# A change to a kernel

A Trainium2 kernel in Tile. Each change is traced through the code before it is run; then its result is given, and at the end why.

## The inputs

From the reference program:

~~~python
D_MODEL = 1024
BATCH = 1
SEQ = 512
DEPTH = 2
N_EVEN = (DEPTH + 1) // 2
N_ODD = DEPTH // 2
D_FF = 2816
POOL_WINDOWS = (2, 4, 8, 16)
POOL_GROUPS = len(POOL_WINDOWS)
POOL_DIM = D_MODEL // 2
POOL_GROUP_DIM = POOL_DIM // POOL_GROUPS
MLA_HEADS = 8
QK_NOPE_DIM = D_MODEL // 16
QK_ROPE_DIM = D_MODEL // 32
QK_HEAD_DIM = QK_NOPE_DIM + QK_ROPE_DIM
V_HEAD_DIM = D_MODEL // 16
Q_LORA_RANK = 3 * D_MODEL // 8
KV_LORA_RANK = D_MODEL // 4
ROPE_THETA = 10000.0
Q_BLOCK = 128
MIX_IN_EVEN = POOL_DIM + Q_LORA_RANK + KV_LORA_RANK + QK_ROPE_DIM
MIX_OUT_EVEN = POOL_DIM + MLA_HEADS * V_HEAD_DIM
CONV_DIM = D_MODEL
CONV_WIDTH = 3
NORM_EPS = 1e-6
DEPTH_2 = 1
MIX_WIDTH = D_MODEL
FNET_WIDTH = MIX_WIDTH // 2
FNET_GROUPS = 4
FNET_GROUP_DIM = FNET_WIDTH // FNET_GROUPS
HEAD_DIM = 64
N_Q_HEADS = (MIX_WIDTH - FNET_WIDTH) // HEAD_DIM
N_KV_HEADS = 2
GQA_GROUP = N_Q_HEADS // N_KV_HEADS
ATTN_WIDTH = N_Q_HEADS * HEAD_DIM
KV_WIDTH = N_KV_HEADS * HEAD_DIM
GRID_W = 64
def setup_inputs(seed=0):
    out = dict(first_inputs(seed))
    for name, value in second_inputs(seed + 1).items():
        if name != "x":
            out[name + "_2"] = value
    return out
def setup_inputs(seed=0):
    import zlib
    import numpy as np
    out = dict(_drawn_inputs(seed))
    spreads = {}
    factors = {'a_q_a_norm': 8.0,
     'a_kv_a_norm': 5.697,
     'a_q_head_norm': 8.0,
     'a_k_head_norm': 8.0,
     'ffn1_norm_2': 4.35,
     'mix_norm_2': 3.957,
     'fnet_b_2': 29.45,
     'q_norm_2': 8.0,
     'k_norm_2': 8.0,
     'ffn2_norm_2': 4.732}
    for name, (base, spread) in spreads.items():
        noise = np.random.default_rng([zlib.crc32(name.encode()), seed]).standard_normal(out[name].shape)
        drawn = base * np.exp(spread * noise) if base else spread * noise
        out[name] = __import__('jax').numpy.asarray(drawn.astype(out[name].dtype))
    for name, factor in factors.items():
        out[name] = (out[name] * factor).astype(out[name].dtype)
    return out
~~~

## The kernel

This version passes the check below. Parts that the changes do not touch are left out, as marked.

~~~python
import heapq
import itertools
from contextlib import ExitStack
import numpy as np
import concourse.bacc as bacc
import concourse.bass as bass
import concourse.tile as tile
from concourse import mybir
from concourse.bass_utils import run_bass_kernel_spmd
F32 = mybir.dt.float32
F32R = mybir.dt.float32r
AF = mybir.ActivationFunctionType
ALU = mybir.AluOpType
AX = mybir.AxisListType
PSUM = bass.MemoryType.PSUM
P = 128
S = 512
D = 1024
KD = D // P
EPS = 1e-6
THETA = 10000.0
NEG = -3.0e38
UNIT = 1032
V_NORM = 0
V_QA = 80
V_KVA = 83
V_QN = 85
V_KN = 86
V_QR = 87
V_QS = 88
V_KR = 89
V_PS = 90
V_CW = 94
V_FB = 118
V_Q2 = 122
V_K2 = 123
V_N = 124
T_COS, T_SIN, T_C2, T_S2, T_MASK = range(5)
WIDE = 16 + S
S_ONE = 0
S_ALL = 128
S_TWO = 192
S_FOUR = 256
S_FOLD = 320
S_BACK = 448
S_ROPE = 960
S_N = 1216
ROWS = 32
def _pack(w):
    k, m = w.shape
    return w.reshape(k // P, P, m // P, P).transpose(2, 1, 0, 3).reshape(m // P, P, k)
def _cols(v):
    return v.reshape(-1, P).T
def _ffn(gate, up, down):
    f = gate.shape[1]
    nf = f // P
    full = nf * P
    gu = np.stack([_pack(gate[:, :full]), _pack(up[:, :full])], 1)
    out = {"gu": gu}
    if f > full:
        mixed = np.concatenate([gate[:, full:], up[:, full:]], 1)
        out["gx"] = _pack(mixed)[0]
        down = np.concatenate([down, down[full:]], 0)
    out["wd"] = _pack(down)
    return out
def _halves(w):
    return np.stack(
        [_pack(w[h * 512 : h * 512 + 512]).reshape(4, 2, P, 512).transpose(0, 2, 1, 3).reshape(4, P, 1024) for h in range(2)]
    )
def _swap(a):
    n = a.shape[-1] // 2
    return np.concatenate([a[..., n:], a[..., :n]], -1)
def _constants():
# ... lines 74 to 81 left out
    row, col = np.repeat(np.arange(8, dtype=f32), 64), np.tile(np.arange(64, dtype=f32), 8)
# ... lines 83 to 98 left out
    s[:64, S_FOLD : S_FOLD + P] = np.tile(np.eye(32, dtype=f32), (2, 4))
# ... lines 100 to 107 left out
    dch = (np.concatenate([np.cos(ch), np.sin(ch)], 1) / 256.0).astype(f32)
# ... lines 109 to 111 left out
def layout(i):
# ... lines 113 to 121 left out
    v[:, V_QN], v[:, V_KN] = np.tile(qh[:64], 2), np.tile(kh[:64], 2)
    v[:, V_QR], v[:, V_QS] = np.tile(qh[64:], 4), np.tile(_swap(qh[64:]), 4)
    v[:, V_KR] = np.tile(np.concatenate([kh[64:], _swap(kh[64:])]), 2)
# ... lines 125 to 153 left out
    w = i["w_in_2"]
    o["b_in"] = _pack(np.concatenate([w[:, 1024:1280], w[:, 512:1024], w[:, :512]], 1))
    o["b_fw"] = i["fnet_w_2"].transpose(1, 0, 2).reshape(P, 512)
    o["b_out"] = _halves(i["w_out_2"])
    return {k: np.ascontiguousarray(a) for k, a in o.items()}
class Net:
    def __init__(self, tc, ctx, t, out, dbg=None):
        self.tc, self.nc, self.t, self.out, self.dbg = tc, tc.nc, t, out, dbg or {}
        nc = self.nc
        self.cp = ctx.enter_context(tc.tile_pool(name="cp", bufs=1))
        self.raws = ctx.enter_context(tc.tile_pool(name="raws", bufs=3))
        self.wts = ctx.enter_context(tc.tile_pool(name="wts", bufs=4))
        self.slabs = ctx.enter_context(tc.tile_pool(name="slabs", bufs=64))
        self.tiny = ctx.enter_context(tc.tile_pool(name="tiny", bufs=8))
        self.ps = ctx.enter_context(tc.tile_pool(name="ps", bufs=8, space=PSUM))
        self.x = [self.cp.tile([P, S], F32, tag=f"x{k}", name=f"x{k}") for k in range(KD)]
        self.vec = self.cp.tile([P, V_N], F32, tag="vec", name="vec")
        self.pe, self.queue, self.count = 0.0, [], itertools.count()
        self.order, self.raw, self.ready, self.loaded, self.used = [], [], [], 0, 0
        self.eps = self.cp.tile([P, 1], F32, tag="eps", name="eps")
        nc.vector.memset(self.eps, EPS)
    def mm(self, out, w, x, start, stop):
        self.nc.tensor.matmul(out, w, x, start=start, stop=stop)
        self.pe += x.free_size() / 2400.0
    def after(self, us, f):
        heapq.heappush(self.queue, (self.pe + us, next(self.count), f))
    def tick(self, everything=False):
        while self.queue and (everything or self.queue[0][0] <= self.pe):
            heapq.heappop(self.queue)[-1]()
    def wide(self, dt=F32, name="s"):
        return self.slabs.tile([P, WIDE], dt, tag="s", name=name)
    def slab(self, dt=F32, name="s"):
        return self.wide(dt, name)[:, :S]
    def bank(self, name="b"):
        return self.ps.tile([P, S], F32, tag="b", name=name)[:, :]
    def table(self, k):
        o = self.slab(name="table")
        self.nc.sync.dma_start(o, self.t["tables"][k])
        return o
    def v(self, i, a=0, b=P):
        return self.vec[a:b, i : i + 1]
    def order_ffn(self, name):
        gu, nk = self.t[name + "gu"], self.t[name + "wd"].shape[2] // P
        keys = [(name + "gu", f, e) for f in range(gu.shape[0]) for e in range(2)]
        keys += [(name + "gx",)] * (name + "gx" in self.t)
        return keys + [(name + "wd", d, slice(None), slice(k * P, min(k + 8, nk) * P)) for d in range(KD) for k in range(0, nk, 8)]
    def order_a(self):
        keys = [("a_in", m) for m in range(7)] + [("a_kup",), ("a_in", 7)]
        keys += [("a_in", 8), ("a_qup", 4), ("a_qup", 6), ("a_in", 9), ("a_qup", 5), ("a_qup", 7)]
        keys += [("a_vup",)] + [("a_qup", m) for m in range(4)] + [("a_pool",)]
        return keys + [("a_out", h, u) for h in range(2) for u in range(4)]
    def order_b(self):
        keys = [("b_in", m) for m in range(6)] + [("b_fw",), ("dch",)]
        keys += [("b_in", m) for m in range(6, 10)] + [("dsq", 0), ("dsq", 1)]
        return keys + [("b_out", h, u) for h in range(2) for u in range(4)]
    def order_c(self):
        return [("c_in", c, e) for c in range(8) for e in range(3)] + [("c_out", m) for m in range(KD)]
    def load(self):
        if len(self.order) > self.loaded:
            key = self.order[self.loaded]
            src = self.t[key[0]][key[1:]] if key[1:] else self.t[key[0]]
            r = self.raws.tile([P, UNIT], F32, tag="r", name="r")
            self.nc.sync.dma_start(r[:, : src.shape[-1]], src)
            self.raw.append((r, src.shape[-1]))
            self.loaded += 1
    def prepare(self):
        if self.raw:
            r, n = self.raw.pop(0)
            w = self.wts.tile([P, 2, UNIT], F32R, tag="w", name="w")
            self.nc.scalar.activation(w[:, 0, :n], r[:, :n], AF.Copy)
            self.nc.vector.tensor_tensor(w[:, 1, :n], r[:, :n], w[:, 0, :n].bitcast(F32), op=ALU.subtract)
            self.ready.append(w)
            self.load()
    def weight(self, key):
        assert key == self.order[self.used], (key, self.order[self.used])
        self.used += 1
        self.top_up()
        return self.ready.pop(0)
    def top_up(self):
        while self.raw and len(self.ready) < 3:
            self.prepare()
    def parts(self, src, hi, lo, scale=None):
        if scale is None:
            self.nc.scalar.activation(hi, src, AF.Copy)
            self.nc.vector.tensor_tensor(lo, src, hi.bitcast(F32), op=ALU.subtract)
        else:
            self.nc.scalar.activation(hi, src, AF.Copy, scale=scale)
            self.nc.vector.scalar_tensor_tensor(lo, src, scale, hi.bitcast(F32), op0=ALU.mult, op1=ALU.subtract)
    def split(self, src, scale=None):
        hi, lo = self.slab(F32R, "hi"), self.slab(F32R, "lo")
        self.parts(src, hi[:, :], lo[:, :], scale)
        return hi, lo
    def mm3(self, out, w, col, x, first, last):
        a, b = w[:, 0, col : col + P], w[:, 1, col : col + P]
        self.mm(out, a, x[0], first, False)
        self.mm(out, a, x[1], False, False)
        self.mm(out, b, x[0], False, last)
    def linear(self, src, xs):
        w = self.weight(src)
        p = self.bank()
        for k, x in enumerate(xs):
            self.mm3(p, w, k * P, x, k == 0, k == len(xs) - 1)
            self.tick()
        return p
    def rsqrt(self, m, n):
        nc = self.nc
        s, y, a, t, r = (self.slab(name=k) for k in ("rs", "ry", "ra", "rt", "rr"))
        nc.scalar.activation(s, m, AF.Sqrt, bias=self.eps, scale=1.0 / n)
        nc.vector.tensor_scalar(a, m, -0.5 / n, -0.5 * EPS, op0=ALU.mult, op1=ALU.add)
        nc.vector.reciprocal(y, s)
        nc.vector.tensor_tensor(t, y, y, op=ALU.mult)
        nc.vector.tensor_tensor(t, t, a, op=ALU.mult)
        nc.vector.scalar_tensor_tensor(r, t, 1.5, y, op0=ALU.add, op1=ALU.mult)
        return r
    def begin_norm(self, n):
        self.gain, self.acc, self.xg = V_NORM + 8 * n, None, []
    def x_ready(self, k, operand=True):
        if operand:
            self.xg.append(self.split(self.x[k], self.v(self.gain + k)))
        self.x_square(k)
    def x_square(self, k):
        nc, x = self.nc, self.x[k]
        if self.acc is None:
            self.acc = self.slab(name="acc")
            nc.scalar.activation(self.acc, x, AF.Square)
        else:
            q = self.slab(name="sq")
            nc.scalar.activation(q, x, AF.Square)
            nc.gpsimd.tensor_tensor(self.acc, self.acc, q, op=ALU.add)
    def end_norm(self):
        self.tick(True)
        self.acc = self.split(self.acc)
        p = self.bank("tot")
        for e in range(2):
            self.mm(p, self.sel[:, S_ONE : S_ONE + P], self.acc[e], e == 0, e == 1)
        return self.rsqrt(p, D)
    def debug(self, name):
        if name in self.dbg:
            for k in range(KD):
                self.nc.sync.dma_start(self.dbg[name][k], self.x[k])
    def ffn(self, name, norm, last=False):
        nc, t = self.nc, self.t
        nf = t[name + "gu"].shape[0]
        xg = self.xg
        r = None
        hs = []
        for f in range(nf):
            pg = self.linear((name + "gu", f, 0), xg)
            if r is None:
                r = self.end_norm()
            pu = self.linear((name + "gu", f, 1), xg)
            hs.append(self.split(self.gated(pg, pu, r, 0, P)))
        tail = None
        if name + "gx" in t:
            p = self.linear((name + "gx",), xg)
            h = self.gated(p, p, r, 64, 64)
            tail = self.slab(F32R, "tail")
            self.parts(h[:64, :], tail[:64, :], tail[64:, :])
        self.begin_norm(norm)
        nk = nf + (tail is not None)
        for d in range(KD):
            p = self.bank()
            for k0 in range(0, nk, 8):
                n = min(8, nk - k0)
                w = self.weight((name + "wd", d, slice(None), slice(k0 * P, (k0 + n) * P)))
                for k in range(k0, k0 + n):
                    if k < nf:
                        self.mm3(p, w, (k - k0) * P, hs[k], k == 0, k == nk - 1)
                    else:
                        for part in range(2):
                            nc.tensor.matmul(p, w[:, part, (k - k0) * P : (k - k0 + 1) * P], tail, start=False, stop=part == 1)
            nc.vector.scalar_tensor_tensor(self.x[d], p, 0.5, self.x[d], op0=ALU.mult, op1=ALU.add)
            self.x_ready(d, not last)
    def gated(self, pg, pu, r, up, rows):
        nc = self.nc
        a, s, u, h = (self.slab(name=k) for k in "asuh")
        nc.vector.tensor_tensor(a[:rows], pg[:rows], r[:rows], op=ALU.mult)
        nc.scalar.activation(s[:rows], a[:rows], AF.Silu)
        nc.gpsimd.tensor_tensor(u[:rows], s[:rows], r[:rows], op=ALU.mult)
        nc.vector.tensor_tensor(h[:rows], pu[up : up + rows], u[:rows], op=ALU.mult)
        return h
    def out_units(self, src, xs, last):
        for u in range(4):
            held = []
            for j in range(2):
                def unit(u=u, j=j, held=held):
                    if j == 0:
                        held.append(self.weight(src + (u,)))
                    m = 2 * u + j
                    p = self.bank()
                    for k in range(4):
                        self.mm3(p, held[0], (4 * j + k) * P, xs[k], k == 0, k == 3)
                    self.nc.vector.tensor_tensor(self.x[m], p, self.x[m], op=ALU.add)
                    if last:
                        self.x_ready(m)
                yield unit
    def constants(self):
        nc, t = self.nc, self.t
        self.ident = self.cp.tile([P, P], F32, tag="id", name="ident")
        self.cnt = self.cp.tile([P, 64], F32, tag="cnt", name="cnt")
        nc.sync.dma_start(self.ident, t["ident"])
        nc.sync.dma_start(self.cnt, t["cnt"])
    def selectors(self):
        nc, t = self.nc, self.t
        self.sel = self.cp.tile([P, S_N], F32R, tag="sel", name="sel")
        for a in range(0, S_N, S):
            b = min(S_N, a + S)
            r = self.slab(name="sels")
            nc.sync.dma_start(r[:, : b - a], t["sels"][:, a:b])
            nc.vector.tensor_copy(self.sel[:, a:b], r[:, : b - a])
    def squares(self, acc, src):
        q = self.slab(name="sq")
        self.nc.scalar.activation(q, src, AF.Square)
        if acc is None:
            return q
        self.nc.gpsimd.tensor_tensor(acc, acc, q, op=ALU.add)
        return acc
    def stat(self, p, src, sel, row, first=False, last=False):
        w = self.sel[:, sel + 31 - row : sel + 31 - row + ROWS]
        for e in range(2):
            self.mm(p[:ROWS], w, src[e], first and e == 0, last and e == 1)
    def by_token(self, p, then):
        nc = self.nc
        z = self.slab(name="rows")
        nc.scalar.activation(z[:ROWS], p[:ROWS], AF.Copy)
        def turn():
            q = self.bank("tok")
            for j in range(4):
                nc.tensor.transpose(q[:, j * ROWS : (j + 1) * ROWS], z[:ROWS, j * P : (j + 1) * P], self.ident[:ROWS, :ROWS])
            o = self.small("tok")
            nc.vector.tensor_copy(o, q[:, : 4 * ROWS].rearrange("p (j e) -> p j e", j=4))
            then(o)
        self.after(1.5, turn)
    def small(self, name):
        return self.tiny.tile([P, 4, ROWS], F32, tag="tok", name=name, bufs=12)
    def small_rsqrt(self, v, n):
        nc = self.nc
        s, y, a, r = (self.small(k)[:, :, :n] for k in ("s", "y", "a", "r"))
        v = v[:, :, :n]
        nc.scalar.activation(s, v, AF.Sqrt)
        nc.vector.reciprocal(y, s)
        nc.vector.scalar_tensor_tensor(a, y, -0.5, y, op0=ALU.mult, op1=ALU.mult)
        nc.vector.tensor_tensor(a, a, v, op=ALU.mult)
        nc.vector.scalar_tensor_tensor(r, a, 1.5, y, op0=ALU.add, op1=ALU.mult)
        return r
    def mean(self, out, src, n):
        self.nc.vector.tensor_scalar(out, src, 1.0 / n, EPS, op0=ALU.mult, op1=ALU.add)
    def to_rows(self, src, n, then):
        def turn():
            p = self.bank("rows")
            for j in range(4):
                self.nc.tensor.transpose(p[:n, j * P : (j + 1) * P], src[:, j, :n], self.ident)
            hi, lo = self.slab(F32R, "rhi"), self.slab(F32R, "rlo")
            self.parts(p[:n], hi[:n], lo[:n])
            then((hi[:n], lo[:n]))
        self.after(2.0, turn)
    def spread(self, rows, col):
        p = self.bank("spread")
        n = rows[0].shape[0]
        for e in range(2):
            self.mm(p, self.sel[:n, col : col + P], rows[e], e == 0, e == 1)
        return p
    def exponents(self, es, ps, mx, scale):
        nc, n = self.nc, len(ps)
        nb, sm, ri = (self.tiny.tile([P, 4], F32, tag=k, name=k, bufs=3) for k in ("nb", "sm", "ri"))
        nc.vector.scalar_tensor_tensor(nb[:, :n], mx[:, :n], -1.0, scale, op0=ALU.mult, op1=ALU.mult)
        def rest():
            for i in range(n):
                nc.scalar.activation(es[i], ps[i], AF.Exp, bias=nb[:, i : i + 1], scale=scale[:, i : i + 1], accum_out=sm[:, i : i + 1])
            nc.vector.reciprocal(ri[:, :n], sm[:, :n])
            for i in range(n):
                nc.gpsimd.tensor_scalar(es[i], es[i], ri[:, i : i + 1], 1.0, op0=ALU.mult, op1=ALU.mult)
        return rest
    def pipeline(self, n, scores, values, transposes, between):
        for u in range(n + 2):
            exponents = scores(u) if u < n else None
            fold = values(u - 2) if u > 1 else None
            evacuate = transposes(u - 1) if 0 < u <= n else None
            self.top_up()
            for f in (exponents, fold, evacuate):
                if f:
                    f()
            between(u)
            self.tick()
    def fold_heads(self, p, o, row):
        nc = self.nc
        t = self.slab(name="fold")
        nc.scalar.activation(t[:64], p[64:], AF.Copy)
        nc.vector.tensor_tensor(o[row : row + 64], p[:64], t[:64], op=ALU.add)
    def mixer_a(self, norm):
        nc, t = self.nc, self.t
        xg = self.xg
        cos, sin = self.table(T_COS), self.table(T_SIN)
        gk = self.tiny.tile([P, 1], F32, tag="gk", name="gk", bufs=1)
# ... lines 448 to 455 left out
        p1 = self.bank("stat")
# ... lines 457 to 467 left out
        def fold_rotary():
            p = self.bank("fold")
            for e in range(2):
                self.mm(p, self.sel[:64, S_FOLD : S_FOLD + P], krot[e][:64], e == 0, e == 1)
            nc.scalar.activation(kz, p, AF.Copy)
        self.after(5.0, fold_rotary)
        for m in range(3):
            p = self.linear(("a_in", 3 + m), xg)
            qx.append(self.split(p, self.v(V_QA + m)))
            sq = self.squares(sq, p)
        g = self.tiny.tile([P, 4, 8], F32, tag="g", name="g", bufs=1)
        def latent_factors(tok):
            m0, f = self.small("m0"), self.small("f")
            self.mean(m0[:, :, :1], tok[:, :, :1], D)
            rt = self.small_rsqrt(m0, 1)
            nc.vector.tensor_tensor(f[:, :, :1], rt, rt, op=ALU.mult)
            nc.vector.tensor_tensor(f[:, :, 1:4], tok[:, :, 1:4], f[:, :, :1].to_broadcast([P, 4, 3]), op=ALU.mult)
            self.mean(m0[:, :, :1], f[:, :, 1:2], 256)
            self.mean(m0[:, :, 1:2], f[:, :, 2:3], 384)
            y = self.small_rsqrt(m0, 2)
            nc.vector.tensor_tensor(g[:, :, :2], y, rt.to_broadcast([P, 4, 2]), op=ALU.mult)
            nc.vector.tensor_copy(g[:, :, 2:3], rt)
            nc.vector.tensor_copy(g[:, :, 3:4], f[:, :, 3:4])
            nc.vector.tensor_tensor(g[:, :, 4:6], g[:, :, :2], g[:, :, :2], op=ALU.mult)
        def sum_queries():
            self.stat(p1, self.split(sq), S_ALL, 2, last=True)
            self.by_token(p1, latent_factors)
        self.after(4.0, sum_queries)
        us = [None] * 4
        def u_tile(g):
            p = self.linear(("a_in", 6 + g), xg)
            u = self.wide(name="u")
            nc.gpsimd.memset(u[:, :16], 0.0)
            nc.vector.tensor_tensor(u[:, 16:], p, r, op=ALU.mult)
            s = u
            for e in range(g + 1):
                h = 1 << e
                n = self.wide(name="w")
                a = 2 * h - 1
                nc.gpsimd.tensor_tensor(n[:, a:], s[:, a:], s[:, a - h : 16 + S - h], op=ALU.add)
                s = n
            def means():
                o = self.slab(name="pooled")
                nc.vector.scalar_tensor_tensor(o[:, 16:], s[:, 32:], 0.5 ** (g + 1), u[:, 32:], op0=ALU.mult, op1=ALU.subtract)
                c = self.tiny.tile([P, 16], F32, tag="c16", name="c16", bufs=2)
                nc.vector.tensor_tensor(c, s[:, 16:32], self.cnt[:, 16 * g : 16 * g + 16], op=ALU.mult)
                nc.vector.tensor_tensor(o[:, :16], c, u[:, 16:32], op=ALU.subtract)
                us[g] = self.split(o)
            self.after(2.0 + 1.3 * (g + 1), means)
        u_tile(0)
        w = self.weight(("a_kup",))
        pk, pq = self.bank("pk"), self.bank("pq")
        kraw, rows = [], []
        for m in range(4):
# ... lines 522 to 527 left out
            z = self.slab(name="kraw")
            nc.scalar.activation(z, p, AF.Copy, scale=gk)
            kraw.append(z)
            self.stat_later(pk, self.squares(None, p), S_TWO, 2 * m, first=m == 0, last=m == 3)
        def key_factors(tok):
            v, fk = self.small("v"), self.small("fk")
            nc.vector.tensor_tensor(v[:, :, :8], tok[:, :, :8], g[:, :, 4:5].to_broadcast([P, 4, 8]), op=ALU.mult)
            nc.vector.tensor_tensor(v[:, :, :8], v[:, :, :8], g[:, :, 3:4].to_broadcast([P, 4, 8]), op=ALU.add)
            self.mean(v[:, :, :8], v[:, :, :8], 96)
            y = self.small_rsqrt(v, 8)
            nc.vector.tensor_tensor(fk[:, :, :8], y, g[:, :, :1].to_broadcast([P, 4, 8]), op=ALU.mult)
            nc.vector.tensor_tensor(fk[:, :, 8:16], y, g[:, :, 2:3].to_broadcast([P, 4, 8]), op=ALU.mult)
            self.to_rows(fk, 16, rows.append)
        self.after(4.0, lambda: self.by_token(pk, key_factors))
        rotary = []
        for u in range(2):
            u_tile(2 + u)
            a, b = self.slab(name="qa"), self.slab(name="qb")
            p = self.linear(("a_qup", 4 + u), qx)
            nc.vector.scalar_tensor_tensor(a, p, self.v(V_QR), cos, op0=ALU.mult, op1=ALU.mult)
            self.stat_later(pq, self.squares(None, p), S_FOUR, 4 * u, first=u == 0)
            p = self.linear(("a_qup", 6 + u), qx)
            nc.vector.scalar_tensor_tensor(b, p, self.v(V_QS), sin, op0=ALU.mult, op1=ALU.mult)
            nc.gpsimd.tensor_tensor(a, a, b, op=ALU.add)
            self.after(2.5, lambda a=a, u=u: rotary.append(self.split(a)))
        qs = [(self.slab(F32R, "qhi"), self.slab(F32R, "qlo")) for _ in range(8)]
        ks = [(self.slab(F32R, "khi"), self.slab(F32R, "klo")) for _ in range(8)]
        def rotary_keys(u):
            p = self.spread(rows[0], S_ROPE + P * u)
            z = self.slab(name="kt")
            nc.vector.tensor_tensor(z, p, kz, op=ALU.mult)
            self.to_heads(ks[4 * u : 4 * u + 4], self.split(z))
        def plain_keys(m):
            p = self.spread(rows[0], S_BACK + P * m)
            nc.vector.tensor_tensor(p, p, kraw[m], op=ALU.mult)
            for e in range(2):
                hi, lo = ks[2 * m + e]
                self.parts(p[64 * e : 64 * e + 64], hi[:64], lo[:64])
        wv = self.weight(("a_vup",))
        vv = []
        def values_of(j):
            p = self.bank()
            for k in range(2):
                a, b = (kv[k][e][:, j * P : (j + 1) * P] for e in range(2))
                c, d = wv[:, 0, k * S : (k + 1) * S], wv[:, 1, k * S : (k + 1) * S]
                self.mm(p, a, c, k == 0, False)
                self.mm(p, b, c, False, False)
                self.mm(p, a, d, False, k == 1)
            self.tick()
            pair = []
            for n in range(2):
                o = self.slab(F32R, "vv")
                o3 = o.rearrange("p (h e) -> p h e", h=4)
                p3 = p[:, 256 * n : 256 * n + 256].rearrange("p (h e) -> p h e", h=4)
                self.parts(p3, o3[:, :, :64], o3[:, :, 64:], g[:, j, :1])
                pair.append(o)
            vv.append(pair)
        for m in range(4):
            p = self.linear(("a_qup", m), qx)
            for e in range(2):
                hi, lo = qs[2 * m + e]
                self.parts(p[64 * e : 64 * e + 64], hi[:64], lo[:64])
            self.stat_later(pq, self.squares(None, p), S_TWO, 2 * m, last=m == 3)
            if m == 1:
                for u in range(2):
                    self.to_heads(qs[4 * u : 4 * u + 4], rotary[u])
            if m == 2:
                rotary_keys(0)
            values_of(m)
        fq = self.tiny.tile([P, 4, 8], F32, tag="fq", name="fq", bufs=1)
        def query_factors(tok):
            v = self.small("v")
            nc.vector.tensor_tensor(v[:, :, :8], tok[:, :, :8], g[:, :, 5:6].to_broadcast([P, 4, 8]), op=ALU.mult)
            self.mean(v[:, :, :8], v[:, :, :8], 96)
            y = self.small_rsqrt(v, 8)
            nc.vector.scalar_tensor_tensor(fq, y, 96.0 ** -0.5, g[:, :, 1:2].to_broadcast([P, 4, 8]), op0=ALU.mult, op1=ALU.mult)
        self.after(2.0, lambda: self.by_token(pq, query_factors))
        plain_keys(0)
        mask = self.table(T_MASK)
        w = self.weight(("a_pool",))
        pooled = []
        for n in range(4):
            p = self.bank()
            self.mm3(p, w, n * P, us[n], True, True)
            self.tick()
            pooled.append(self.split(p, self.v(V_PS + n)))
        plain_keys(1)
        self.tick(True)
        heads, es, pts = [], {}, {}
        def scores(h):
# ... lines 618 to 620 left out
            for i in range(4):
                c = max((i + 1) * P, 256)
                ps.append(self.bank("sc"))
                p = ps[i][:, :c]
                a, b = (qs[h][e][:96, i * P : (i + 1) * P] for e in range(2))
                self.mm(p, a, ks[h][0][:96, :c], True, False)
                self.mm(p, b, ks[h][0][:96, :c], False, False)
                self.mm(p, a, ks[h][1][:96, :c], False, True)
            ps = [p[:, : (i + 1) * P] for i, p in enumerate(ps)]
            mx = self.tiny.tile([P, 4], F32, tag="mx", name="mx", bufs=3)
# ... lines 631 to 633 left out
        def transposes(h):
            pt = [(self.slab(F32R, "pth"), self.slab(F32R, "ptl")) for _ in range(3)]
            pts[h] = pt
            for e in range(2):
                nc.gpsimd.memset(pt[2][e][:, 256:384].bitcast(F32), 0.0)
            ps = []
            for j in range(4):
                if j < 3:
                    ps.append(self.bank("pt"))
                o = 384 if j == 3 else 0
                for i in range(j, 4):
                    nc.tensor.transpose(ps[-1][:, o + (i - j) * P : o + (i - j + 1) * P], es[h][i][:, j * P : (j + 1) * P], self.ident)
            def evacuate():
                for j in range(4):
                    o = 384 if j == 3 else 0
                    n = (4 - j) * P
                    hi, lo = (x[:, o : o + n] for x in pt[min(j, 2)])
                    self.parts(ps[min(j, 2)][:, o : o + n], hi, lo)
            return evacuate
        def values(h):
            if h % 2 == 0:
                heads.append(self.slab(name="heads"))
            p = self.bank("pv")
            for j in range(4):
                for e in range(2):
                    x = pts[h][min(j, 2)][e]
                    x = (x[:, :512], x[:, :384], x[:, :256], x[:, 256:512])[j]
                    self.mm(p[:, S - x.shape[1] :], vv[j][h // 4][:, (h % 4) * P : (h % 4 + 1) * P], x, j == 0 and e == 0, j == 3 and e == 1)
            return lambda p=p, o=heads[-1]: self.fold_heads(p, o, 64 * (h % 2))
        fill = list(self.out_units(("a_out", 0), pooled, False))
        def between(h):
            if h in (1, 3):
                plain_keys((h + 3) // 2)
            if h == 0:
                rotary_keys(1)
            if h > 0 and fill:
                fill.pop(0)()
        self.pipeline(8, scores, values, transposes, between)
        for f in fill:
            f()
        self.begin_norm(norm)
        for f in self.out_units(("a_out", 1), [self.split(o) for o in heads], True):
            f()
    def stat_later(self, p, src, sel, row, wait=0.0, **flags):
        def go():
            hi, lo = self.slab(F32R, "hi"), self.slab(F32R, "lo")
            self.nc.scalar.activation(hi, src, AF.Copy)
            self.nc.gpsimd.tensor_tensor(lo, src, hi.bitcast(F32), op=ALU.subtract)
            self.after(3.0, lambda: self.stat(p, (hi, lo), sel, row, **flags))
        if wait:
            self.after(wait, go)
        else:
            go()
    def to_heads(self, heads, src):
        for b, head in enumerate(heads):
            for e in range(2):
                self.nc.sync.dma_start(head[e][64:96].bitcast(F32), src[e][32 * b : 32 * b + 32].bitcast(F32))
    def mixer_c(self, norm):
        nc, t = self.nc, self.t
        xg = self.xg
        r = None
        ys = []
        for c in range(8):
            pc = self.linear(("c_in", c, 0), xg)
            if r is None:
                r = self.end_norm()
            ph = self.linear(("c_in", c, 1), xg)
            pb = self.linear(("c_in", c, 2), xg)
            a, u, y, b = (self.slab(name=k) for k in "auyb")
            nc.vector.tensor_tensor(a, pc, r, op=ALU.mult)
            nc.gpsimd.tensor_tensor(a, a, r, op=ALU.mult)
            nc.vector.tensor_tensor(u, ph, a, op=ALU.mult)
            nc.vector.tensor_scalar(y, u, self.v(V_CW + 16 + c), None, op0=ALU.mult)
            for j in (1, 2):
                nc.vector.scalar_tensor_tensor(y[:, j:], u[:, : S - j], self.v(V_CW + 8 * (2 - j) + c), y[:, j:], op0=ALU.mult, op1=ALU.add)
            nc.gpsimd.tensor_tensor(y, y, r, op=ALU.mult)
            nc.vector.tensor_tensor(b, pb, y, op=ALU.mult)
            ys.append(self.split(b))
        self.begin_norm(norm)
        for m in range(KD):
            p = self.linear(("c_out", m), ys)
            nc.vector.tensor_tensor(self.x[m], p, self.x[m], op=ALU.add)
            self.x_ready(m)
    def mixer_b(self, norm):
        nc, t = self.nc, self.t
        xg = self.xg
        cos, sin = self.table(T_C2), self.table(T_S2)
        swap = list(range(16, 32)) + list(range(16))
        def rotary(p, gain, then=None):
            z, a, b = (self.slab(name=k) for k in "zab")
            nc.scalar.activation(z, p, AF.Copy, scale=self.v(gain))
            nc.vector.stream_shuffle(b, z, swap)
            nc.gpsimd.tensor_tensor(b, b, sin, op=ALU.mult)
            nc.vector.tensor_tensor(a, z, cos, op=ALU.mult)
            def end():
                nc.vector.tensor_tensor(a, a, b, op=ALU.add)
                if then:
                    then(a)
            self.after(3.0, end)
            return a
        p1, pq = self.bank("stat"), self.bank("pq")
        p = self.linear(("b_in", 0), xg)
        self.tick(True)
        self.after(2.0, lambda acc=self.split(self.acc): self.stat(p1, acc, S_ALL, 0, first=True))
        self.stat_later(p1, self.squares(None, p), S_TWO, 1, last=True)
        kz = rotary(p, V_K2)
        p = self.linear(("b_in", 1), xg)
        vz = self.slab(name="v")
        nc.scalar.activation(vz, p, AF.Copy)
        rt = self.tiny.tile([P, 4, 2], F32, tag="rt", name="rt", bufs=1)
        kd = [[self.slab(F32R, "kd") for _ in range(2)] for _ in range(2)]
        def key_factors(tok):
            m0, f, fk = self.small("m0"), self.small("f"), self.small("fk")
            self.mean(m0[:, :, :1], tok[:, :, :1], D)
            y = self.small_rsqrt(m0, 1)
            nc.vector.tensor_copy(rt[:, :, :1], y)
            nc.vector.tensor_tensor(rt[:, :, 1:], y, y, op=ALU.mult)
            nc.vector.tensor_tensor(f[:, :, :2], tok[:, :, 1:3], rt[:, :, 1:].to_broadcast([P, 4, 2]), op=ALU.mult)
            self.mean(f[:, :, :2], f[:, :, :2], 64)
            y = self.small_rsqrt(f, 2)
            nc.vector.tensor_tensor(fk[:, :, :2], y, rt[:, :, :1].to_broadcast([P, 4, 2]), op=ALU.mult)
            self.to_rows(fk, 2, lambda rows: self.after(1.5, lambda: keys(rows)))
        def keys(rows):
            p = self.spread(rows, S_BACK)
            nc.vector.tensor_tensor(kz, p, kz, op=ALU.mult)
            khl = self.split(kz)
            for g in range(2):
                for e in range(2):
                    for a in (0, 64):
                        nc.sync.dma_start(kd[g][e][a : a + 64].bitcast(F32), khl[e][64 * g : 64 * g + 64].bitcast(F32))
        self.after(1.0, lambda: self.by_token(p1, key_factors))
        qs = []
        def queries(z):
            for e in range(2):
                o = self.slab(F32R, "qs")
                a, b = 64 * e, 64 - 64 * e
                self.parts(z[a : a + 64], o[a : a + 64], o[b : b + 64])
                qs.append(o)
        for m in range(4):
            p = self.linear(("b_in", 2 + m), xg)
            self.stat_later(pq, self.squares(None, p), S_TWO, 2 * m, first=m == 0, last=m == 3)
            rotary(p, V_Q2, queries)
        fq = self.tiny.tile([P, 4, 8], F32, tag="fq", name="fq", bufs=1)
        def query_factors(tok):
            v = self.small("v")
            nc.vector.tensor_tensor(v[:, :, :8], tok[:, :, :8], rt[:, :, 1:].to_broadcast([P, 4, 8]), op=ALU.mult)
            self.mean(v[:, :, :8], v[:, :, :8], 64)
            y = self.small_rsqrt(v, 8)
            nc.vector.scalar_tensor_tensor(fq, y, 0.125, rt[:, :, :1].to_broadcast([P, 4, 8]), op0=ALU.mult, op1=ALU.mult)
        self.after(3.0, lambda: self.by_token(pq, query_factors))
        fs = []
        def f_tile(g):
            fs.append(self.split(self.linear(("b_in", 6 + g), xg)))
        chan = []
        w = self.weight(("b_fw",))
        c = self.weight(("dch",))
        for _ in range(2):
            chan.append((self.slab(F32R, "ch"), self.slab(F32R, "cl")))
        for k in range(2):
            p = self.bank()
            a, b = c[:, 0, k * P : (k + 1) * P], c[:, 1, k * P : (k + 1) * P]
            self.mm(p, a, w[:, 0, :S], True, False)
            self.mm(p, a, w[:, 1, :S], False, False)
            self.mm(p, b, w[:, 0, :S], False, True)
            for u in range(2):
                src = p[:, 256 * u : 256 * u + 256].rearrange("p (g e) -> p g e", g=2)
                hi, lo = (chan[u][e].rearrange("p (g c e) -> p g c e", g=2, c=2)[:, :, k] for e in range(2))
                self.parts(src, hi, lo)
        vv = [self.slab(F32R, "vv") for _ in range(2)]
        def turn_values():
            p = self.bank("tr")
            for j in range(4):
                nc.tensor.transpose(p[:, j * P : (j + 1) * P], vz[:, j * P : (j + 1) * P], self.ident)
            p3 = p.rearrange("p (j e) -> p j e", j=4)
            nc.vector.tensor_tensor(p3, p3, rt[:, :, :1].to_broadcast([P, 4, P]), op=ALU.mult)
            for g in range(2):
                o = vv[g].rearrange("p (j e) -> p j e", j=4)
                self.parts(p3[:, :, 64 * g : 64 * g + 64], o[:, :, :64], o[:, :, 64:])
        self.after(3.0, turn_values)
        for n in range(3):
            f_tile(n)
        self.tick(True)
        es, pts = {}, {}
        heads, pv = [], []
        def scores(u):
            h, ps = u // 2, []
            for i in (u % 2 * 2, u % 2 * 2 + 1):
                p = self.bank("sc")
                for e in range(2):
                    self.mm(p, qs[h][:, i * P : (i + 1) * P], kd[h // 4][e], e == 0, e == 1)
                ps.append(p)
            mx = self.tiny.tile([P, 4], F32, tag="mx", name="mx", bufs=3)
            for n, p in enumerate(ps):
                nc.vector.tensor_reduce(mx[:, n : n + 1], p, AX.X, ALU.max)
            es[u] = [self.slab(name="e") for _ in range(2)]
            return self.exponents(es[u], ps, mx, fq[:, u % 2 * 2 : u % 2 * 2 + 2, h])
        def transposes(u):
            ps = []
            for g in range(2):
                ps.append(self.bank("pt"))
                for n in range(4):
                    j, i = 2 * g + n // 2, n % 2
                    nc.tensor.transpose(ps[g][:, n * P : (n + 1) * P], es[u][i][:, j * P : (j + 1) * P], self.ident)
            def evacuate():
                pts[u] = [self.split(p) for p in ps]
            return evacuate
        def values(u):
            h, c = u // 2, u % 2 * 256
            if u % 4 == 0:
                heads.append(self.slab(name="heads"))
            if u % 2 == 0:
                pv.append(self.bank("pv"))
            p = pv[-1][:, c : c + 256]
            for j in range(4):
                for e in range(2):
                    self.mm(p, vv[h // 4][:, j * P : (j + 1) * P], pts[u][j // 2][e][:, j % 2 * 256 : j % 2 * 256 + 256], j == 0 and e == 0, j == 3 and e == 1)
            if u % 2:
                return lambda p=pv[-1], o=heads[-1]: self.fold_heads(p, o, 64 * (h % 2))
        seq, four, held = [], [], []
        def channels(g):
            out = []
            for u in range(2):
                p = self.bank()
                hi, lo = self.slab(F32R, "fh"), self.slab(F32R, "fl")
                for e in range(2):
                    j = 2 * u + e
                    o = slice(256 * e, 256 * e + 256)
                    a, b = (fs[g][n][:, j * P : (j + 1) * P] for n in range(2))
                    c, d = (chan[g // 2][n][:, 256 * (g % 2) : 256 * (g % 2) + 256] for n in range(2))
                    self.mm(p[:, o], a, c, True, False)
                    self.mm(p[:, o], b, c, False, False)
                    self.mm(p[:, o], a, d, False, True)
                for e in range(2):
                    o = slice(256 * e, 256 * e + 256)
                    self.parts(p[:, o], hi[:, o], lo[:, o], rt[:, 2 * u + e, :1])
                out.append((hi, lo))
            seq.append(out)
        def tokens(k, g):
            if g == 0:
                held.append(self.weight(("dsq", k)))
            w = held[k]
            p = self.bank()
            o = p[:, :258]
            for j in range(4):
                a, b = (seq[g][j // 2][n][:, 256 * (j % 2) + P * k : 256 * (j % 2) + P * (k + 1)] for n in range(2))
                c, d = (w[:, n, 258 * j : 258 * j + 258] for n in range(2))
                self.mm(o, a, c, j == 0, False)
                self.mm(o, b, c, False, False)
                self.mm(o, a, d, False, j == 3)
            if k == 0:
                e = self.slab(name="even")
                nc.scalar.activation(e[:, :257], p[:, :257], AF.Identity, bias=self.v(V_FB + g))
                four.append(e)
            else:
                y = self.slab(name="four")
                e = four[g]
                nc.vector.tensor_tensor(y[:, :257], e[:, :257], p[:, :257], op=ALU.subtract)
                nc.vector.tensor_tensor(y[:, 257:], e[:, 255:0:-1], p[:, 255:0:-1], op=ALU.add)
                four[g] = self.split(y)
        fill = [(24, lambda: f_tile(3))]
        fill += [(6, lambda g=g: channels(g)) for g in range(4)]
        fill += [(6, lambda k=k, g=g: tokens(k, g)) for k in range(2) for g in range(4)]
        fill += [(12, f) for f in self.out_units(("b_out", 0), four, False)]
        total, done = sum(n for n, _ in fill), [0]
        def between(u):
            while fill and done[0] + fill[0][0] / 2 <= total * (u + 1.5) / 17.5:
                n, f = fill.pop(0)
                f()
                done[0] += n
        self.pipeline(16, scores, values, transposes, between)
        for _, f in fill:
            f()
        self.begin_norm(norm)
        for f in self.out_units(("b_out", 1), [self.split(o) for o in heads], True):
            f()
    def final(self):
        r = self.end_norm()
        for k in range(KD):
            nc = self.nc
            nc.vector.scalar_tensor_tensor(self.x[k], self.x[k], self.v(self.gain + k), r, op0=ALU.mult, op1=ALU.mult)
            nc.sync.dma_start(self.out[k], self.x[k])
    def start(self, norm):
# ... lines 916 to 922 left out
        for k in range(KD):
            self.xg.append(self.split(self.x[k], self.v(self.gain + k)))
            if k == 1:
                self.prepare()
        for k in range(KD):
            self.after(0.6 * k, lambda k=k: self.x_square(k))
        self.selectors()
        self.constants()
# ... lines 931 to 952 left out
def program(tc, t, out, dbg=None):
    with ExitStack() as ctx:
        net = Net(tc, ctx, t, out, dbg)
        with tc.manual_schedule():
            net.run()
def kernel(**inputs):
    arrays = layout({k: np.asarray(a) for k, a in inputs.items()})
    nc = bacc.Bacc("TRN2", target_bir_lowering=False, num_devices=1)
    t = {k: nc.dram_tensor(k, a.shape, F32, kind="ExternalInput").ap() for k, a in arrays.items()}
    out = nc.dram_tensor("out", (KD, P, S), F32, kind="ExternalOutput").ap()
    with tile.TileContext(nc) as tc:
        program(tc, t, out)
    r = run_bass_kernel_spmd(nc, [arrays], core_ids=[0])
    return np.ascontiguousarray(r.results[0]["out"].reshape(D, S).T).reshape(1, S, D)
~~~

## The check

Each version is built for the chip and then run in the instruction-level simulator with its race detector on. The run must end, and the outputs must be finite and agree with the reference within bounds. A version can fail by a data race, a semaphore race, a deadlock, NaN or inf, wrong values, a read of memory that it has not written, or a refusal by the build. The simulator fills memory that was never written with NaN and refuses most reads of bytes that still belong to an earlier tile. Tile gives a tile its slot at its first write; tiles of one tag take their slots in the order in which the code first writes them, while other ready work may be reordered; a deadlock over slots is found when the kernel is built.

## Change 1, to the kernel above

~~~diff
--- before.py
+++ after.py
@@ -203,7 +203,7 @@
         keys += [("a_vup",)] + [("a_qup", m) for m in range(4)] + [("a_pool",)]
         return keys + [("a_out", h, u) for h in range(2) for u in range(4)]
     def order_b(self):
-        keys = [("b_in", m) for m in range(6)] + [("b_fw",), ("dch",)]
+        keys = [("b_in", m) for m in (0, 2, 3, 4, 5, 1)] + [("b_fw",), ("dch",)]
         keys += [("b_in", m) for m in range(6, 10)] + [("dsq", 0), ("dsq", 1)]
         return keys + [("b_out", h, u) for h in range(2) for u in range(4)]
     def order_c(self):
@@ -239,6 +239,23 @@
         else:
             self.nc.scalar.activation(hi, src, AF.Copy, scale=scale)
             self.nc.vector.scalar_tensor_tensor(lo, src, scale, hi.bitcast(F32), op0=ALU.mult, op1=ALU.subtract)
+    def all_parts(self, pairs, scale=None):
+        nc = self.nc
+        for src, hi, _ in pairs:
+            if scale is None:
+                nc.scalar.activation(hi, src, AF.Copy)
+            else:
+                nc.scalar.activation(hi, src, AF.Copy, scale=scale)
+        for src, hi, lo in pairs:
+            if scale is None:
+                nc.vector.tensor_tensor(lo, src, hi.bitcast(F32), op=ALU.subtract)
+            else:
+                nc.vector.scalar_tensor_tensor(lo, src, scale, hi.bitcast(F32), op0=ALU.mult, op1=ALU.subtract)
+    def soft_split(self, src):
+        hi, lo = self.slab(F32R, "hi"), self.slab(F32R, "lo")
+        self.nc.scalar.activation(hi, src, AF.Copy)
+        self.nc.gpsimd.tensor_tensor(lo, src, hi.bitcast(F32), op=ALU.subtract)
+        return hi, lo
     def split(self, src, scale=None):
         hi, lo = self.slab(F32R, "hi"), self.slab(F32R, "lo")
         self.parts(src, hi[:, :], lo[:, :], scale)
@@ -560,9 +577,7 @@
         def plain_keys(m):
             p = self.spread(rows[0], S_BACK + P * m)
             nc.vector.tensor_tensor(p, p, kraw[m], op=ALU.mult)
-            for e in range(2):
-                hi, lo = ks[2 * m + e]
-                self.parts(p[64 * e : 64 * e + 64], hi[:64], lo[:64])
+            self.all_parts([(p[64 * e : 64 * e + 64], *(x[:64] for x in ks[2 * m + e])) for e in range(2)])
         wv = self.weight(("a_vup",))
         vv = []
         def values_of(j):
@@ -574,20 +589,18 @@
                 self.mm(p, b, c, False, False)
                 self.mm(p, a, d, False, k == 1)
             self.tick()
-            pair = []
+            pair = [self.slab(F32R, "vv") for _ in range(2)]
+            both = []
             for n in range(2):
-                o = self.slab(F32R, "vv")
-                o3 = o.rearrange("p (h e) -> p h e", h=4)
+                o3 = pair[n].rearrange("p (h e) -> p h e", h=4)
                 p3 = p[:, 256 * n : 256 * n + 256].rearrange("p (h e) -> p h e", h=4)
-                self.parts(p3, o3[:, :, :64], o3[:, :, 64:], g[:, j, :1])
-                pair.append(o)
+                both.append((p3, o3[:, :, :64], o3[:, :, 64:]))
+            self.all_parts(both, g[:, j, :1])
             vv.append(pair)
         for m in range(4):
             p = self.linear(("a_qup", m), qx)
-            for e in range(2):
-                hi, lo = qs[2 * m + e]
-                self.parts(p[64 * e : 64 * e + 64], hi[:64], lo[:64])
             self.stat_later(pq, self.squares(None, p), S_TWO, 2 * m, last=m == 3)
+            self.all_parts([(p[64 * e : 64 * e + 64], *(x[:64] for x in qs[2 * m + e])) for e in range(2)])
             if m == 1:
                 for u in range(2):
                     self.to_heads(qs[4 * u : 4 * u + 4], rotary[u])
@@ -676,10 +689,8 @@
             f()
     def stat_later(self, p, src, sel, row, wait=0.0, **flags):
         def go():
-            hi, lo = self.slab(F32R, "hi"), self.slab(F32R, "lo")
-            self.nc.scalar.activation(hi, src, AF.Copy)
-            self.nc.gpsimd.tensor_tensor(lo, src, hi.bitcast(F32), op=ALU.subtract)
-            self.after(3.0, lambda: self.stat(p, (hi, lo), sel, row, **flags))
+            parts = self.soft_split(src)
+            self.after(3.0, lambda: self.stat(p, parts, sel, row, **flags))
         if wait:
             self.after(wait, go)
         else:
@@ -737,9 +748,6 @@
         self.after(2.0, lambda acc=self.split(self.acc): self.stat(p1, acc, S_ALL, 0, first=True))
         self.stat_later(p1, self.squares(None, p), S_TWO, 1, last=True)
         kz = rotary(p, V_K2)
-        p = self.linear(("b_in", 1), xg)
-        vz = self.slab(name="v")
-        nc.scalar.activation(vz, p, AF.Copy)
         rt = self.tiny.tile([P, 4, 2], F32, tag="rt", name="rt", bufs=1)
         kd = [[self.slab(F32R, "kd") for _ in range(2)] for _ in range(2)]
         def key_factors(tok):
@@ -784,6 +792,9 @@
         fs = []
         def f_tile(g):
             fs.append(self.split(self.linear(("b_in", 6 + g), xg)))
+        p = self.linear(("b_in", 1), xg)
+        vz = self.slab(name="v")
+        nc.scalar.activation(vz, p, AF.Copy)
         chan = []
         w = self.weight(("b_fw",))
         c = self.weight(("dch",))
@@ -806,12 +817,13 @@
                 nc.tensor.transpose(p[:, j * P : (j + 1) * P], vz[:, j * P : (j + 1) * P], self.ident)
             p3 = p.rearrange("p (j e) -> p j e", j=4)
             nc.vector.tensor_tensor(p3, p3, rt[:, :, :1].to_broadcast([P, 4, P]), op=ALU.mult)
+            both = []
             for g in range(2):
                 o = vv[g].rearrange("p (j e) -> p j e", j=4)
-                self.parts(p3[:, :, 64 * g : 64 * g + 64], o[:, :, :64], o[:, :, 64:])
+                both.append((p3[:, :, 64 * g : 64 * g + 64], o[:, :, :64], o[:, :, 64:]))
+            self.all_parts(both)
         self.after(3.0, turn_values)
-        for n in range(3):
-            f_tile(n)
+        f_tile(0)
         self.tick(True)
         es, pts = {}, {}
         heads, pv = [], []
@@ -854,7 +866,6 @@
             out = []
             for u in range(2):
                 p = self.bank()
-                hi, lo = self.slab(F32R, "fh"), self.slab(F32R, "fl")
                 for e in range(2):
                     j = 2 * u + e
                     o = slice(256 * e, 256 * e + 256)
@@ -863,10 +874,10 @@
                     self.mm(p[:, o], a, c, True, False)
                     self.mm(p[:, o], b, c, False, False)
                     self.mm(p[:, o], a, d, False, True)
-                for e in range(2):
-                    o = slice(256 * e, 256 * e + 256)
-                    self.parts(p[:, o], hi[:, o], lo[:, o], rt[:, 2 * u + e, :1])
-                out.append((hi, lo))
+                z = self.slab(name="z")
+                f = rt[:, 2 * u : 2 * u + 2, :1].to_broadcast([P, 2, 256])
+                nc.vector.tensor_tensor(z.rearrange("p (j e) -> p j e", j=2), p.rearrange("p (j e) -> p j e", j=2), f, op=ALU.mult)
+                out.append(self.soft_split(z))
             seq.append(out)
         def tokens(k, g):
             if g == 0:
@@ -890,8 +901,11 @@
                 nc.vector.tensor_tensor(y[:, :257], e[:, :257], p[:, :257], op=ALU.subtract)
                 nc.vector.tensor_tensor(y[:, 257:], e[:, 255:0:-1], p[:, 255:0:-1], op=ALU.add)
                 four[g] = self.split(y)
-        fill = [(24, lambda: f_tile(3))]
-        fill += [(6, lambda g=g: channels(g)) for g in range(4)]
+        fill = []
+        for g in range(4):
+            if g < 3:
+                fill.append((24, lambda g=g: f_tile(g + 1)))
+            fill.append((6, lambda g=g: channels(g)))
         fill += [(6, lambda k=k, g=g: tokens(k, g)) for k in range(2) for g in range(4)]
         fill += [(12, f) for f in self.out_units(("b_out", 0), four, False)]
         total, done = sum(n for n, _ in fill), [0]
~~~

### Trace

1. The hunks, in order.
- `order_b`: the weight keys become `b_in` 0, 2, 3, 4, 5, 1, then `b_fw`, `dch`.
- `all_parts` and `soft_split` are new helpers over existing operands. `soft_split` takes two slabs of tag `s`.
- `plain_keys`: both `hi` copies come first, then both `lo` subtractions, from one PSUM bank `p`.
- `values_of`: the two `vv` slabs are taken first, then `all_parts` with scale `g[:, j, :1]`.
- The `a_qup` loop: `squares` now precedes the split of `p`.
- `stat_later` calls `soft_split`.
- `mixer_b`: `linear(("b_in", 1))` and `vz` move from after `rotary(p, V_K2)` to after the queries.
- `turn_values` uses `all_parts`; only `f_tile(0)` stays before the `tick(True)`.
- `channels`: one scaled multiply from PSUM into slab `z`, then `soft_split(z)`.
- `fill`: `f_tile(1..3)` alternate with `channels(0..3)`.

2. Does the order of `weight` calls still meet `assert key == self.order[self.used]`? The calls are `b_in` 0, then `2 + m` for m = 0..3 (2, 3, 4, 5), then 1, `b_fw`, `dch`, then `b_in` 6 from `f_tile(0)`. In `fill` come 7, 8, 9 and then `dsq` 0 at `tokens(0, 0)`, `dsq` 1 at `tokens(1, 0)`, and `b_out`. That equals the new list. For slots of tag `w`, `b_fw` and `dch` are held together with two in `ready`: four, which is `bufs=4`. The next write, for `b_in` 6, follows all emitted readers of both in the code. The assertion and the slots hold.

3. The helpers. In `all_parts`, each `lo` subtraction reads `hi.bitcast(F32)` written by an activation earlier in the same call. Tile orders the engines by these accesses. In `plain_keys` the pairs are `p[0:64]`, `p[64:128]` against `ks[2m+e][:64]`, the same regions as before. In `values_of`, `o3` covers the halves of each `vv` slab, 64 + 64 per head, so all 512 columns are written. `turn_values` passes the same slices as before. The operands of the helpers are unchanged in kind.

4. `squares` before the split in the `a_qup` loop: both only read `p`, so the swap cannot change a value. `soft_split` in `stat_later` takes `src` from `squares`, an SBUF slab, so its `nc.gpsimd.tensor_tensor` has no PSUM operand, which the Trainium skill's page on PSUM forbids for GpSimd.

5. `channels`: are the shapes and bytes right? `rt[:, 2u : 2u+2, :1].to_broadcast([P, 2, 256])` scales block j = 2u + e at columns 256e, the factor the old `rt[:, 2 * u + e, :1]` gave. The multiply has one PSUM input `p` and writes all 512 columns of `z`; the GpSimd step then reads SBUF only. In `fill`, `channels(1)` follows `f_tile(2)`, and `channels(3)` follows `f_tile(3)`, so `fs[g]` exists on every trip. This part stands.

6. The moved `b_in` 1 block. `vz` is written before `after(3.0, turn_values)` is queued, so its own reader is late enough. The removed `linear` also advanced `self.pe`, though: 8 chunks × 3 matmuls × 512 / 2400 = 5.12. Its inner `self.tick()` drained the heap. Which queued entries relied on that advance?

7. After `linear(("b_in", 0))` and `self.tick(True)`, let `self.pe` be T. The statements after it, none of which calls `mm`, now run as follows:
- `self.after(2.0, lambda acc=...: self.stat(p1, acc, S_ALL, 0, first=True))`: due T + 2.0.
- `self.stat_later(p1, ..., S_TWO, 1, last=True)`: `wait` is 0, so `go()` runs at once and queues its `stat` at T + 3.0.
- `rotary(p, V_K2)`: `end` at T + 3.0.
- `rt`, `kd` and the definitions: nothing that moves `self.pe`.
- `self.after(1.0, lambda: self.by_token(p1, key_factors))`: due T + 1.0.

In the version before, 5.12 lay in between, so this last entry was due at T + 6.12, behind both `stat` calls. Now it has the smallest key of the three.

8. The heap run by hand in `linear(("b_in", 2))`, each chunk adding 0.64:
- k = 0: `pe` = T + 0.64; nothing is due.
- k = 1: T + 1.28; `by_token(p1, key_factors)` pops. It emits `nc.scalar.activation(z[:ROWS], p[:ROWS], AF.Copy)` on `p1` and queues `turn` at T + 2.78.
- k = 2: T + 1.92; nothing.
- k = 3: T + 2.56; the first `stat` pops, with the `start` flag on its first matmul.
- k = 4: T + 3.20; `turn` pops (2.78), then the last `stat` and `end` (3.0).

9. Could any earlier instruction have written `p1`? It is made by `p1, pq = self.bank("stat"), self.bank("pq")` in `mixer_b`, and `bank` only calls `self.ps.tile`. The printed writers are the two `stat` calls. The activation of step 8 therefore reads `p1` in the code before its first write. Tile derives dependencies from accesses in traced order, so the later matmul is ordered after this read as a write after a read; nothing turns it round. The bank either holds never-written bytes or those of an earlier tile of tag `b`. Further on, `turn` would transpose that copy and `key_factors` would fill `rt` from it.

10. Is the order a matter of schedule? `self.pe` is a Python count and the heap is sorted while the code is traced, so the inversion occurs on every build. The lines left out cannot alter it: `tick(True)` empties the queue just before, and T cancels.

11. Weighing. The rest of the diff traced clean. The certain fault is the read of `p1` by `by_token` ahead of both `stat` matmuls, because the moved `linear` no longer separates the 1.0 delay from those of 2.0 and 3.0. The forecast is a refused read of bytes that this tile has never written. A less likely form is the builder itself rejecting a tile read before its first write; wrong or NaN values would only follow later.

Verdict before the run: it reads memory that it has not written, or goes out of bounds (chance of passing: 3 in 100).

### Result

The version read memory that it had not written, or went out of bounds.

~~~text
RuntimeError: Attempt to read data for psum tensor stat_14925 (id: 423) accessed memory that's potentially conflicting with
  - b_14387 (line 188, 
~~~

## Trying a fix

Steps 7 to 9 found this fault: `stat_14925` is the `p1` bank, read by `by_token` at T + 1.0 before its first write, and `b_14387` (line 188) an earlier `bank` tile; the message is cut there. The read must come after both `stat` calls, so its delay must exceed 3.0.

~~~diff
--- before.py
+++ after.py
@@ -770,5 +770,5 @@
                     for a in (0, 64):
                         nc.sync.dma_start(kd[g][e][a : a + 64].bitcast(F32), khl[e][64 * g : 64 * g + 64].bitcast(F32))
-        self.after(1.0, lambda: self.by_token(p1, key_factors))
+        self.after(4.0, lambda: self.by_token(p1, key_factors))
         qs = []
         def queries(z):
~~~

The heap now yields `stat` at T + 2.0, the last `stat` and `end` at T + 3.0, then `by_token` at T + 4.0. The four query projections advance `pe` by 20.48, so `rt` is written before `query_factors` and `turn_values`. The risk is slabs: `f_tile(3)` runs with `xg` and two `seq` entries live, about 50 of 64 by hand count. Rounding in `channels` is a smaller risk. Chance of passing: 88 in 100.

The patched version passed the check.

The run confirms that `by_token` at T + 4.0 clears the refused read; the patched version was not run on a chip. The patch cures the fault: both `stat` calls come first, and no part of the change is given up. "its delay must exceed 3.0" is false: equal due times fall to `next(self.count)`, so 3.0 suffices. Placing the `after` line behind the first query `linear` would also serve. The slab and rounding estimates were not tested singly.

## Why change 1 failed

The deciding rule is in the code: `after` pushes `self.pe + us`, and `tick` pops the smallest due time. A delay therefore counts from where `self.pe` stands when the line is traced. The kernel before the change had the same `after(1.0, ...)` line, but the `linear` in front of it advanced `self.pe` past both `stat` entries first.

A chip would be harmed too (not run): the program itself copies `p1` before its sums exist. By the Trainium skill's PSUM page, PSUM data persists until it is overwritten, so old bytes would feed `rt` and the key factors.

The trace in hindsight. Steps 7 to 9 decided it: the order of the pops that they find holds, though two of their numbers do not.

- Step 2, "The next write, for `b_in` 6": false. `weight(("b_fw",))` already prepares `b_in` 6 and `weight(("dch",))` prepares `b_in` 7; the next write is `b_in` 8. The slots still hold.
- Step 7, "due at T + 6.12": false. The two `stat` calls add 4 × 512 / 2400 = 0.85, so it was T + 6.97.
- Step 8, "k = 4: T + 3.20; `turn` pops (2.78)": false. The first `stat` raises 2.56 to 2.99, so `turn` pops at k = 3, and k = 4 stands at 3.63.

The result settles step 9's alternative: the bytes belonged to an earlier tile of tag `b`.

To carry over. When a block of matmuls moves in code whose callbacks fire by a running matmul-time count, recompute the due time of every callback queued around its old place, and check that each reader of a bank still pops after that bank's writers.
